# A change to a kernel

A Trainium2 kernel in raw Bass. Each change is traced through the code before it is run; then its result is given, and at the end why.

## The inputs

From the reference program:

~~~python
D_MODEL = 1024
BATCH = 1
SEQ = 512
DEPTH = 2
N_A_LAYERS = DEPTH // 2
N_B_LAYERS = DEPTH - N_A_LAYERS
CONV_WIDTH = 2 * D_MODEL
CONV_KERNEL = 31
N_HEADS = 16
QK_NOPE_DIM = 128
QK_ROPE_DIM = 64
V_HEAD_DIM = 128
KV_LORA_RANK = D_MODEL // 4
Q_LORA_RANK = D_MODEL // 2
ROPE_THETA = 10000.0
Q_BLOCK = 128
LN_EPS = 1e-5
RMS_EPS = 1e-6
MASK_VALUE = -1e30
kernel_name = "yoco_conformer_conv_mla_deepnorm"
_drawn_inputs = setup_inputs
def setup_inputs(seed: int = 0) -> dict:
    key = jax.random.key(seed)
    ks = jax.random.split(key, 20)
    f32 = jnp.float32
    beta = (8.0 * DEPTH) ** -0.25
    E = CONV_WIDTH
    HV = N_HEADS * V_HEAD_DIM
    def dense(k, shape, fan_in, scale=1.0):
        return jax.random.normal(k, shape, f32) * (scale * fan_in ** -0.5)
    def gain(k, shape):
        return 1.0 + 0.02 * jax.random.normal(k, shape, f32)
    def small(k, shape):
        return 0.02 * jax.random.normal(k, shape, f32)
    return {
        "x": jax.random.normal(ks[0], (BATCH, SEQ, D_MODEL), f32),
        "positions": jnp.broadcast_to(jnp.arange(SEQ, dtype=jnp.int32), (BATCH, SEQ)),
        "ln_g": gain(ks[1], (DEPTH, D_MODEL)),
        "ln_b": small(ks[2], (DEPTH, D_MODEL)),
        "a_w_in": dense(ks[3], (N_A_LAYERS, D_MODEL, 3 * E), D_MODEL),
        "a_b_in": small(ks[4], (N_A_LAYERS, 3 * E)),
        "a_conv_w": dense(ks[5], (N_A_LAYERS, CONV_KERNEL, E), CONV_KERNEL),
        "a_conv_b": small(ks[6], (N_A_LAYERS, E)),
        "a_norm_g": gain(ks[7], (N_A_LAYERS, E)),
        "a_norm_b": small(ks[8], (N_A_LAYERS, E)),
        "a_w_out": dense(ks[9], (N_A_LAYERS, E, D_MODEL), E, beta),
        "a_b_out": small(ks[10], (N_A_LAYERS, D_MODEL)),
        "kv_w_down": dense(ks[11], (D_MODEL, KV_LORA_RANK + QK_ROPE_DIM), D_MODEL),
        "kv_norm_g": gain(ks[12], (KV_LORA_RANK,)),
        "kv_w_uk": dense(ks[13], (KV_LORA_RANK, N_HEADS, QK_NOPE_DIM), KV_LORA_RANK),
        "kv_w_uv": dense(ks[14], (KV_LORA_RANK, N_HEADS, V_HEAD_DIM), KV_LORA_RANK),
        "b_w_in": dense(ks[15], (N_B_LAYERS, D_MODEL, Q_LORA_RANK + HV), D_MODEL),
        "b_q_norm_g": gain(ks[16], (N_B_LAYERS, Q_LORA_RANK)),
        "b_w_uq": dense(ks[17], (N_B_LAYERS, Q_LORA_RANK, N_HEADS, QK_NOPE_DIM + QK_ROPE_DIM), Q_LORA_RANK),
        "b_w_out": dense(ks[18], (N_B_LAYERS, HV, D_MODEL), HV, beta),
    }
def setup_inputs(seed=0):
    import zlib
    import numpy as np
    out = dict(_drawn_inputs(seed))
    spreads = {}
    factors = {'a_b_in': 8.0,
     'a_conv_b': 8.0,
     'a_norm_g': 8.0,
     'a_norm_b': 8.0,
     'a_b_out': 4.085,
     'kv_norm_g': 8.0,
     'b_q_norm_g': 8.0}
    for name, (base, spread) in spreads.items():
        noise = np.random.default_rng([zlib.crc32(name.encode()), seed]).standard_normal(out[name].shape)
        drawn = base * np.exp(spread * noise) if base else spread * noise
        out[name] = __import__('jax').numpy.asarray(drawn.astype(out[name].dtype))
    for name, factor in factors.items():
        out[name] = (out[name] * factor).astype(out[name].dtype)
    return out
~~~

## The kernel

This version passes the check below. Parts that the changes do not touch are left out, as marked.

~~~python
from contextlib import ExitStack
import numpy as np
import concourse.bass as bass
from concourse import mybir
F32 = mybir.dt.float32
F32R = mybir.dt.float32r
I32 = mybir.dt.int32
ALU = mybir.AluOpType
ACT = mybir.ActivationFunctionType
P = 128
BANK = 512
DEPTH = 2
D_MODEL = 1024
SEQ = 512
CONV_WIDTH = 2 * D_MODEL
TAPS = 31
PAD = TAPS - 1
N_HEADS = 16
NOPE = 128
ROPE = 64
V_DIM = 128
KV_RANK = D_MODEL // 4
Q_RANK = D_MODEL // 2
ALPHA = (2.0 * DEPTH) ** 0.25
# ... lines 25 to 30 left out
KD = D_MODEL // P
CT = CONV_WIDTH // P
RT = SEQ // P
KQ = Q_RANK // P
KV = KV_RANK // P
PAIRS = N_HEADS // 2
# ... lines 37 to 42 stand in the diff
LAT0 = OUT0 + CT
LATENTS = KV + 1 + KQ
ROPE_CHUNK = LAT0 + KV
BZ0 = LAT0 + LATENTS
FIN0 = BZ0 + N_HEADS
RAW_SLOTS = 2
SLOTS = 4
RESIDENT = SLOTS
UV = 0
QR = UV + KV * 2 * V_DIM
UK = QR + KQ * 2 * ROPE
QN = UK + KV * 2 * NOPE
BUNDLE = QN + KQ * 2 * NOPE
BUNDLE_PARTS = ((UV, UK), (UK, BUNDLE))
# ... lines 57 to 61 left out
V_QG = V_KVG + KV
V_ALL = V_QG + KQ
# ... lines 64 to 69 left out
def wait(eng, semaphore, value):
    if not isinstance(value, int) or value > 0:
        eng.wait_ge(semaphore, value)
def trunk_kernel(nc, x, positions, ln_g, ln_b, a_w_in, a_b_in, a_conv_w, a_conv_b, a_norm_g,
# ... lines 74 to 78 left out
    w_out_a = a_w_out.rearrange("a (k p) n -> (a k) p n", p=P)
    w_down = kv_w_down.rearrange("(k p) n -> p k n", p=P)
    w_in_b = b_w_in.rearrange("a (k p) n -> p (a k) n", p=P)
    w_out_b = b_w_out.rearrange("a (k p) n -> (a k) p n", p=P)
# ... lines 83 to 85 left out
    with ExitStack() as ctx:
# ... lines 87 to 94 left out
        def at(name, base, offset_words, shape, dtype=F32):
            return nc.alloc_sbuf_tensor_at(name, shape, dtype, offset=base + 4 * offset_words)
# ... lines 97 to 101 left out
        TILE = SEQ
        reg_x = region(8 * TILE)
        reg_xt = region(16 * TILE)
        reg_u = region(CT * (SEQ + PAD))
        reg_acc = region(CT * TILE)
        reg_z = region(CT * TILE)
# ... lines 108 to 119 left out
        bn = own("bn", [P, RT, HALVES, 6])
# ... lines 121 to 130 left out
        w_raw = [at(f"w_raw{i}", reg_w, i * CHUNK, [P, CHUNK]) for i in range(RAW_SLOTS)]
        w_hi = [at(f"w_hi{i}", reg_w, (RAW_SLOTS + i) * CHUNK, [P, CHUNK], F32R) for i in range(SLOTS)]
        w_lo = [at(f"w_lo{i}", reg_w, (RAW_SLOTS + SLOTS + i) * CHUNK, [P, CHUNK], F32R)
# ... lines 134 to 162 left out
        res = at("res", reg_xt, 0, [P, RT, D_MODEL])
        ln_rows = at("ln_rows", reg_xt, 8 * TILE, [P, 3, D_MODEL])
        ln_rows_b = at("ln_rows_b", reg_x, 0, [P, 2, D_MODEL])
# ... lines 166 to 184 left out
        gate = at("gate", reg_z, 0, [P, N_HEADS, SEQ])
# ... lines 186 to 191 left out
        qr_lo = at("qr_lo", reg_u, 15 * TILE, [P, SEQ], F32R)
        qr_stack = [[at(f"qr_stack{i}_{e}", reg_e, (2 * i + e) * TILE, [P, SEQ], F32R) for e in range(2)]
                    for i in range(2)]
        head_rows = (slice(0, ROPE), slice(ROPE, 2 * ROPE))
        bundle_raw = at("bundle_raw", reg_xt, 8 * TILE, [P, BUNDLE])
        prob_at = [0, 1, 3, 6]
        def bundle_tiles(name, slot, places):
            return [at(f"{name}{slot}_{n}", base, offset, [P, hi - lo], F32R)
                    for n, ((base, offset), (lo, hi)) in enumerate(zip(places, BUNDLE_PARTS))]
# ... lines 201 to 207 left out
        def piece(parts, lo, hi):
            n = 0 if hi <= UK else 1
            return parts[n][:, lo - BUNDLE_PARTS[n][0]:hi - BUNDLE_PARTS[n][0]]
        score_order = (3, 2, 1, 0)
        score_bank = (0, 3, 1, 0)
        turn_groups = ((3, ((3, 0),), 1), (1, ((1, 0),), 3), (2, ((2, 0), (0, 3 * P)), 4))
# ... lines 214 to 221 stand in the diff
        w_landed = [sem(f"w_landed{i}") for i in range(RAW_SLOTS)]
        w_hi_ready, w_lo_ready, w_used = sem("w_hi_ready"), sem("w_lo_ready"), sem("w_used")
        ident_ready, consts_ready = sem("ident_ready"), sem("consts_ready")
        vec_turned, taps_turned, vec_ready = sem("vec_turned"), sem("taps_turned"), sem("vec_ready")
        taps_hi_ready, taps_lo_ready, taps_ready = sem("taps_hi_ready"), sem("taps_lo_ready"), sem("taps_ready")
        x_turned, xt_hi_ready, xt_lo_ready = sem("x_turned"), sem("xt_hi_ready"), sem("xt_lo_ready")
        table_step, angles_ready, rope_ready = sem("table_step"), sem("angles_ready"), sem("rope_ready")
        evacuated = sem("evacuated")
# ... lines 230 to 238 left out
        var_ready, rstd_cols_ready, rstd_diag_ready, rstd_spread, rstd_ready, stat_step = (
            sem("var_ready"), sem("rstd_cols_ready"), sem("rstd_diag_ready"), sem("rstd_spread"), sem("rstd_ready"),
            sem("stat_step"))
        scaled, silu_done, gated, g_hi_ready, g_lo_ready = (
            sem("scaled"), sem("silu_done"), sem("gated"), sem("g_hi_ready"), sem("g_lo_ready"))
        res_landed, res_scaled, res_ready = sem("res_landed"), sem("res_scaled"), sem("res_ready")
        y_done, y_step, var_row_ready, rstd_row_ready, rstd_step, row_ready = (
            sem("y_done"), sem("y_step"), sem("var_row_ready"), sem("rstd_row_ready"),
# ... lines 247 to 260 left out
        scores_done, masked, neg_top_ready, exp_done, inv_ready, prob_ready = (
            sem("scores_done"), sem("masked"), sem("neg_top_ready"), sem("exp_done"),
            sem("inv_ready"), sem("prob_ready"))
        prob_turned, pt_hi_ready, pt_lo_ready, pv_done, gate_ready = (
            sem("prob_turned"), sem("pt_hi_ready"), sem("pt_lo_ready"), sem("pv_done"), sem("gate_ready"))
# ... lines 266 to 268 left out
        SHARED_TILE = 2
# ... lines 270 to 272 left out
        PROJ_BANK = (7, 5, 6, 7, 5, 5, 6)
# ... lines 274 to 288 left out
        def _(sp):
            def raw_free(c):
                wait(sp, w_hi_ready, c - RAW_SLOTS + 1)
                wait(sp, w_lo_ready, c - RAW_SLOTS + 1)
            def load_columns(slot, source, column):
                sp.dma_start(w_raw[slot][:].rearrange("p (k m) -> p k m", m=P),
                             source[:, :, bass.ds(column, P)]).then_inc(w_landed[slot], 16)
            def load_value_gate(j, first=0):
                for s in range(first, ROUND):
                    for w in range(2):
                        raw_free(2 * ROUND * j + 2 * s + w)
# ... lines 300 to 306 left out
            for row, vector, n in ((V_BIN, a_b_in, 3 * CT), (V_CONVB, a_conv_b, CT),
                                   (V_NG, a_norm_g, CT), (V_NB, a_norm_b, CT), (V_QG, b_q_norm_g, KQ)):
                sp.dma_start(vec_raw[row:row + n, :], vector.rearrange("a (n p) -> (a n) p", p=P)
                             ).then_inc(small_landed, 16)
            sp.dma_start(vec_raw[V_KVG:V_KVG + KV, :], kv_norm_g.rearrange("(n p) -> n p", p=P)
                         ).then_inc(small_landed, 16)
            sp.dma_start(freq[:], rope_freq).then_inc(small_landed, 16)
            sp.dma_start(pos_int[:], positions.broadcast_to([P, SEQ])).then_inc(small_landed, 16)
            load_value_gate(0, 1)
            with sp.Fori(1, ROUNDS) as j:
                load_value_gate(j)
            with sp.Fori(0, ROUNDS) as j:
# ... lines 319 to 336 stand in the diff
                if n < KV:
                    load_columns(c % 2, w_down, n * P)
                elif n == KV:
                    halves = w_raw[c % 2][:].rearrange("p (k b m) -> p b k m", b=2, m=ROPE)
                    for b in range(2):
                        sp.dma_start(halves[:, b], w_down[:, :, KV_RANK:KV_RANK + ROPE]
                                     ).then_inc(w_landed[c % 2], 16)
                else:
                    load_columns(c % 2, w_in_b, (n - KV - 1) * P)
            for i in range(ROUND):
                raw_free(BZ0 + i)
                load_columns((BZ0 + i) % 2, w_in_b, Q_RANK + i * P)
            sp.wait_ge(evacuated, OUT0 + KV + 1)
            for b in range(4):
                sp.dma_start(k_swap[32 * b:32 * b + 32, :], lat[32 * (b ^ 1):32 * (b ^ 1) + 32, KV, :]
                             ).then_inc(k_swapped, 16)
            with sp.Fori(1, ROUNDS - 1) as j:
                for s in range(ROUND):
                    raw_free(BZ0 + ROUND * j + s)
                    load_columns((BZ0 + s) % 2, w_in_b, Q_RANK + (ROUND * j + s) * P)
            def load_bundle(p):
                wait(sp, bundle_hi_ready, 2 * p)
                wait(sp, bundle_lo_ready, 2 * p)
                for off, source in ((UK, w_uk), (UV, w_uv)):
                    sp.dma_start(bundle_raw[:, off:off + KV * 2 * NOPE].rearrange("p (k m) -> p k m", k=KV),
                                 source[:, :, bass.ds(p * 2 * NOPE, 2 * NOPE)]).then_inc(bundle_landed, 16)
# ... lines 363 to 374 left out
            for i in range(N_HEADS - ROUND, N_HEADS):
                if i == N_HEADS - 2:
                    sp.wait_ge(lat_scaled, LATENTS)
                    load_bundle(0)
                raw_free(BZ0 + i)
# ... lines 380 to 388 left out
            with sp.Fori(0, PAIRS // 2 - 1) as i:
                for e in range(1, 3):
                    load_bundle(2 * i + e + 1)
                    swap_rotary(2 * i + e)
                    move_rotary_lo(2 * i + e, e % 2)
# ... lines 394 to 404 stand in the diff
                    sp.dma_start(ln_rows_b[:, 1, :], ln_b[1:2, :].broadcast_to([P, D_MODEL])
                                 ).then_inc(ln_rows_landed, 16)
            for r in range(RT):
                for half in range(HALVES):
                    cols = slice(half * BANK, (half + 1) * BANK)
                    sp.wait_ge(row_ready, HALVES * (RT + r) + half + 1)
                    sp.dma_start(out_rows[:, r, cols], res[:, r, cols]).then_inc(stored, 16)
            sp.wait_ge(stored, 16 * RT * HALVES)
        @block.gpsimd
        def _(pool):
# ... lines 415 to 426 left out
            def split_lo(c, raw, slot):
                pool.wait_ge(w_hi_ready, c + 1)
                wait(pool, w_used, c - SLOTS + 1)
                nc.gpsimd.tensor_tensor(w_lo[slot][:], w_raw[raw][:], w_hi[slot][:].bitcast(F32),
                                        ALU.subtract).then_inc(w_lo_ready, 1)
            def glu(t, slot):
                pool.wait_ge(evacuated, 2 * t + 2)
                nc.gpsimd.tensor_tensor(u[:, bass.ds(t, 1), PAD:].rearrange("p o n -> p (o n)"), val[slot][:], sig[slot][:],
                                        ALU.mult).then_inc(u_ready, 1)
# ... lines 436 to 454 left out
            def conv_matrices(j, part):
                pool.wait_ge(w_used, 2 * ROUND * j - 1)
                lo, hi = (0, TAPS // 2) if part == 0 else (TAPS // 2, TAPS)
                n = hi - lo
                taps = conv_w_hi[:, bass.ds(j * (ROUND * TAPS) - TAPS + lo, n)].bitcast(F32)
                nc.gpsimd.tensor_tensor(diag_hi[:, lo:hi, :],
                                        ident[:].unsqueeze(1).broadcast_to([P, n, P]),
                                        taps.unsqueeze(2).broadcast_to([P, n, P]),
                                        ALU.mult).then_inc(diag_hi_ready, 1)
            def conv_input_lo(j):
                pool.wait_ge(cu_hi_ready, j)
                nc.gpsimd.tensor_tensor(cu_lo[:], u[:, bass.ds(ROUND * j - 1, 1), :].rearrange("p o n -> p (o n)"),
                                        cu_hi[:].bitcast(F32), ALU.subtract).then_inc(cu_lo_ready, 1)
# ... lines 468 to 506 left out
            def turned_lo(q):
                r, half = q // 2, q % 2
                cut = (slice(None), slice(4 * half, 4 * half + 4), slice(r * P, (r + 1) * P))
                pool.wait_ge(ht_hi_ready, q + 1)
                pool.wait_ge(ht_copied, q + 1)
                nc.gpsimd.tensor_tensor(ht_lo[cut], ht_copy[:, q, :].rearrange("p (k n) -> p k n", k=4),
                                        ht_hi[cut].bitcast(F32), ALU.subtract).then_inc(ht_lo_pool, 1)
            def split_bundle_lo(p, slot, part):
                lo, hi = BUNDLE_PARTS[part]
# ... lines 516 to 555 left out
        def _(act):
# ... lines 557 to 585 left out
            def tap_times_u(k, slot):
# ... lines 587 to 589 left out
                nc.scalar.activation(tap_product[slot][:], u[:, SHARED_TILE, bass.ds(k, SEQ)],
                                     ACT.Identity if bias else ACT.Copy,
                                     scale=conv_w[:, bass.ds(k + SHARED_TILE * TAPS, 1)], **bias).then_inc(product_ready, 1)
            def conv_matrices(j, part):
                if part == 0:
                    act.wait_ge(w_used, 2 * ROUND * j - 1)
                for k in range(*((0, TAPS // 2) if part == 0 else (TAPS // 2, TAPS))):
                    nc.scalar.activation(
                        diag_lo[:, k, :], ident[:], ACT.Copy,
                        scale=conv_w_lo[:, bass.ds(j * (ROUND * TAPS) - TAPS + k, 1)].bitcast(F32)
# ... lines 600 to 709 left out
            def split_bundle_hi(p, slot, part):
                lo, hi = BUNDLE_PARTS[part]
# ... lines 712 to 715 left out
            def keep_rotary(p):
                act.wait_ge(proj_done, 7 * p + 1)
                wait(act, qr_lo_ready, 32 * p)
                nc.scalar.activation(qr_raw[:], bank[PROJ_BANK[0]][:], ACT.Copy).then_inc(qr_kept, 1)
            def rotary_hi(p, slot):
                act.wait_ge(qr_rotated, p + 1)
                for e in range(2):
                    rows = head_rows[e]
# ... lines 724 to 771 left out
            def transposed_hi(h):
                for g, (from_bank, group, _) in enumerate(turn_groups):
                    act.wait_ge(prob_turned, 3 * h + g + 1)
                    for b, first in group:
                        nc.scalar.activation(pt_hi[:, 0:b + 1, b * P:(b + 1) * P],
                                             bank[from_bank][:, first:first + (b + 1) * P].rearrange(
                                                 "p (k n) -> p k n", k=b + 1), ACT.Copy).then_inc(pt_hi_ready, 1)
            act.wait_ge(w_used, FIN0)
# ... lines 780 to 788 left out
            def head(g, s):
# ... lines 790 to 800 left out
                else:
                    keep_head(2 * g + s // 2, 1)
                    p = 2 * g + s // 2 + 1
                    if not isinstance(p, int) or p < PAIRS:
                        keep_rotary(p)
                        keep_values(p, (s // 2 + 1) % 2)
# ... lines 807 to 818 stand in the diff
            nc.vector.memset(vsum[:], 0.0).then_inc(sums_cleared, 1)
            for q in range(2 * RT):
                r, half = q // 2, q % 2
                dve.wait_ge(xt_hi_ready, q + 1)
                cut = (slice(None), slice(4 * half, 4 * half + 4), slice(r * P, (r + 1) * P))
                nc.vector.tensor_tensor(xt_lo[cut], bank[q % 4][:].rearrange("p (k n) -> p k n", k=4),
                                        xt_hi[cut].bitcast(F32), ALU.subtract).then_inc(xt_lo_ready, 1)
# ... lines 826 to 832 left out
            chained(nc.vector.tensor_scalar(angle[:], pos[:], freq[:, 0:1], None, ALU.mult))
            chained(nc.vector.tensor_scalar(turns[:], angle[:], 1.0 / TWO_PI, ROUNDER, ALU.mult, ALU.add))
            chained(nc.vector.tensor_scalar(turns[:], turns[:], -ROUNDER, None, ALU.add))
            for part in (PI_A, PI_B, PI_C):
                chained(nc.vector.scalar_tensor_tensor(out=angle[:], in0=turns[:], scalar=-part, in1=angle[:],
                                                       op0=ALU.mult, op1=ALU.add))
            chained(nc.vector.tensor_scalar(angle_c[:], angle[:], 0.5 * np.pi, None, ALU.add))
            chained(nc.vector.tensor_scalar(turns[:], angle_c[:], PI_SAFE, -TWO_PI, ALU.is_gt, ALU.mult))
            chained(nc.vector.tensor_tensor(angle_c[:], angle_c[:], turns[:], ALU.add))
            chained(nc.vector.tensor_scalar(angle_c[:], angle_c[:], PI_SAFE, -PI_SAFE, ALU.min, ALU.max))
            chained(nc.vector.tensor_scalar(angle[:], angle[:], PI_SAFE, -PI_SAFE, ALU.min, ALU.max))
            nc.vector.tensor_scalar(angle[:], angle[:], freq[:, 1:2], None, ALU.mult).then_inc(angles_ready, 1)
            dve.wait_ge(taps_hi_ready, 1)
            nc.vector.tensor_copy(conv_w[:], bank[4][:, 0:CT * TAPS]).then_inc(taps_ready, 1)
            nc.vector.tensor_tensor(conv_w_lo[:], bank[4][:, 0:CT * TAPS], conv_w_hi[:].bitcast(F32),
                                    ALU.subtract).then_inc(taps_lo_ready, 1)
            DVE_TILES = ROUND - 1
            def convolve(first, starts, done):
                taken, last_of, pos = [0] * len(starts), [0] * len(starts), 0
                while min(taken) < TAPS:
                    for i, begin in enumerate(starts):
# ... lines 854 to 859 left out
                        if k == 0:
                            dve.wait_ge(u_ready, t + 1)
                            nc.vector.tensor_scalar(acc_t, shifted, tap, vec[:, bass.ds(V_CONVB + t, 1)],
                                                    ALU.mult, ALU.add).then_inc(tap_done, 1)
                        else:
                            dve.wait_ge(tap_done, done + last_of[i])
                            nc.vector.scalar_tensor_tensor(out=acc_t, in0=shifted, scalar=tap, in1=acc_t,
                                                           op0=ALU.mult, op1=ALU.add).then_inc(tap_done, 1)
# ... lines 868 to 870 left out
            def add_to_csum(t, n):
                wait(dve, csum_done, n)
                nc.vector.tensor_tensor(csum[:], csum[:], acc[:, bass.ds(t, 1), :].rearrange("p o n -> p (o n)"),
                                        ALU.add).then_inc(csum_done, 1)
# ... lines 875 to 897 left out
            for t in range(CT + 2):
# ... lines 899 to 902 left out
                if t >= 2 and t % 2 == 0:
                    dve.wait_ge(squared, t - 1)
                    wait(dve, vsum_done, t // 2 - 1)
                    nc.vector.tensor_tensor(vsum[:], vsum[:], sq[(t - 2) % 4][:], ALU.add).then_inc(vsum_done, 1)
# ... lines 907 to 911 left out
            def refined_rstd(var, std, t, rstd, ready):
                stat(nc.vector.reciprocal(rstd, std))
                stat(nc.vector.tensor_tensor(t, rstd, rstd, ALU.mult))
                stat(nc.vector.tensor_tensor(t, t, var, ALU.mult))
                stat(nc.vector.tensor_scalar(t, t, -0.5, 1.5, ALU.mult, ALU.add))
                nc.vector.tensor_tensor(rstd, rstd, t, ALU.mult).then_inc(ready, 1)
            dve.wait_ge(var_done, 1)
            nc.vector.tensor_scalar(var_cols[:], bank[7][:, 0:RT], 1.0 / CONV_WIDTH, LN_EPS, ALU.mult, ALU.add
                                    ).then_inc(var_ready, 1)
            dve.wait_ge(rstd_cols_ready, 1)
            for b in range(RT):
                nc.vector.tensor_scalar(rstd_diag[:, b * P:(b + 1) * P], ident[:], rstd_cols[:, b:b + 1], None,
                                        ALU.mult).then_inc(rstd_diag_ready, 1)
            dve.wait_ge(rstd_ready, 1)
            dve.wait_ge(centered, CT)
            def gate_branch(t):
                dve.wait_ge(silu_done, t + 1)
                dve.wait_ge(evacuated, Z0 + t + 1)
                nc.vector.tensor_tensor(acc[:, t, :], acc[:, t, :], z_a[:, t, :], ALU.mult).then_inc(gated, 1)
            def branch_lo(t):
                dve.wait_ge(g_hi_ready, t + 1)
                nc.vector.tensor_tensor(g_lo[:, t, :], acc[:, t, :], g_hi[:, t, :].bitcast(F32), ALU.subtract
                                        ).then_inc(g_lo_ready, 1)
            for t in range(CT + 6):
                if t < CT:
                    nc.vector.tensor_tensor(acc[:, t, :], acc[:, t, :], rstd_a[:], ALU.mult).then_inc(scaled, 1)
                if 3 <= t < CT + 3:
# ... lines 939 to 957 stand in the diff
                    nc.vector.scalar_tensor_tensor(out=halves[half], in0=halves[half], scalar=mean_var[:, r, 0:1],
                                                   in1=rows[:, 0, cols[half]], op0=ALU.subtract, op1=ALU.mult
# ... lines 960 to 966 stand in the diff
            dve.wait_ge(res_ready, RT)
            def turned_lo(r):
                for q in (2 * r, 2 * r + 1):
                    cut = (slice(None), slice(4 * (q % 2), 4 * (q % 2) + 4), slice(r * P, (r + 1) * P))
                    dve.wait_ge(ht_hi_ready, q + 1)
# ... lines 972 to 978 stand in the diff
                instruction.then_inc(b_step, 1)
                bcount[0] += 1
                dve.wait_ge(b_step, bcount[0])
            dve.wait_ge(row_ready, 2 * RT)
            for which, tiles in ((0, range(KV)), (1, range(KV + 1, LATENTS))):
                for m in tiles:
                    dve.wait_ge(evacuated, OUT0 + m + 1)
                    if m == tiles[0]:
                        b_next(nc.vector.tensor_tensor(b_sum[:, which, :], lat[:, m, :], lat[:, m, :], ALU.mult))
                    else:
                        b_next(nc.vector.tensor_tensor(b_sq[:], lat[:, m, :], lat[:, m, :], ALU.mult))
                        b_next(nc.vector.tensor_tensor(b_sum[:, which, :], b_sum[:, which, :], b_sq[:], ALU.add))
            dve.wait_ge(k_swapped, 64)
            dve.wait_ge(rope_ready, 2)
            b_next(nc.vector.tensor_tensor(lat[:, KV, :], lat[:, KV, :], cos[:], ALU.mult))
            b_next(nc.vector.tensor_tensor(k_swap[:], k_swap[:], sin[:], ALU.mult))
            for which, rank in ((0, KV_RANK), (1, Q_RANK)):
                dve.wait_ge(b_sum_done, which + 1)
                nc.vector.tensor_scalar(b_var[:, which, :], bank[4 + which][:], 1.0 / rank, RMS_EPS,
                                        ALU.mult, ALU.add).then_inc(b_var_ready, 1)
            dve.wait_ge(b_std_ready, 1)
            dve.wait_ge(b_var_ready, 2)
            for which in range(2):
                refined_rstd(b_var[:, which, :], b_std[:, which, :], b_newton[:], b_rstd[:, which, :], b_rstd_ready)
                dve.wait_ge(b_rstd_ready, which + 1)
            for m in range(LATENTS):
                if m == KV:
                    nc.vector.tensor_tensor(lat[:, KV, :], lat[:, KV, :], k_swap[:], ALU.add).then_inc(lat_scaled, 1)
# ... lines 1007 to 1011 left out
            for m in range(LATENTS):
                dve.wait_ge(lat_hi_ready, m + 1)
                hi, lo = ((ckv_hi[:, m, :], ckv_lo[:, m, :]) if m < KV else (kr_hi[:], kr_lo[:]) if m == KV
                          else (cq_hi[:, m - KV - 1, :], cq_lo[:, m - KV - 1, :]))
                nc.vector.tensor_tensor(lo, lat[:, m, :], hi.bitcast(F32), ALU.subtract).then_inc(lat_lo_ready, 1)
            def mask_scores(h):
                for i, b in enumerate(score_order):
                    n = (b + 1) * P
                    dve.wait_ge(scores_done, RT * h + i + 1)
# ... lines 1021 to 1038 left out
            def rotary_lo(p, slot):
                for e in range(2):
                    rows = head_rows[e]
                    dve.wait_ge(qr_hi_ready, 2 * p + e + 1)
                    nc.vector.tensor_tensor(qr_lo[rows, :], qr_raw[rows, :], qr_stack[slot][e][rows, :].bitcast(F32),
                                            ALU.subtract).then_inc(qr_split, 1)
            def pair_lo(p, slot):
                for half in range(2):
                    dve.wait_ge(proj_hi_ready, 6 * p + half + 1)
                    cut = (slice(None), slice(2 * half, 2 * half + 2), slice(None))
                    nc.vector.tensor_tensor(v_lo[slot][cut], bank[PROJ_BANK[1 + half]][:].rearrange("p (t n) -> p t n", t=2),
                                            v_hi[slot][cut].bitcast(F32), ALU.subtract).then_inc(proj_lo_ready, 1)
            def head_lo(p, e):
                for n, (hi, lo) in enumerate(((k_hi, k_lo), (q_hi, q_lo))):
                    dve.wait_ge(proj_hi_ready, 6 * p + 2 + 2 * e + n + 1)
                    nc.vector.tensor_tensor(lo[e][:], bank[PROJ_BANK[3 + 2 * e + n]][:], hi[e][:].bitcast(F32),
                                            ALU.subtract).then_inc(proj_lo_ready, 1)
            def transposed_lo(h):
                n = 0
                for from_bank, group, _ in turn_groups:
                    n += len(group)
                    dve.wait_ge(pt_hi_ready, RT * h + n)
                    for b, first in group:
                        cut = (slice(None), slice(0, b + 1), slice(b * P, (b + 1) * P))
# ... lines 1063 to 1065 left out
            def gate_head(h):
                dve.wait_ge(pv_done, h + 1)
                tile = gate[:, bass.ds(h, 1), :].rearrange("p o n -> p (o n)")
                nc.vector.tensor_tensor(tile, bank[4][:], tile, ALU.mult).then_inc(gate_ready, 1)
            dve.wait_ge(consts_ready, 4)
            rotary_lo(0, 0)
            dve.wait_ge(w_used, FIN0)
# ... lines 1073 to 1094 left out
                    if not isinstance(p, int) or p < PAIRS:
                        pair_lo(p, (s // 2 + 1) % 2)
                transposed_lo(h)
            dve.wait_ge(evacuated, OUT0 + LATENTS + N_HEADS)
            heads_loop(dve, head)
            for k in range(CT):
# ... lines 1101 to 1111 stand in the diff
                last = None
                for n, (s_hi, s_lo, m_hi, m_lo) in enumerate(parts):
                    for m, (a, b) in enumerate(((s_lo, m_hi), (s_hi, m_lo), (s_hi, m_hi))):
                        last = nc.tensor.matmul(out_ap, a, b, start=(start and n == 0 and m == 0),
                                                stop=(stop and n == len(parts) - 1 and m == 2))
                return last
            pe.wait_ge(ident_ready, 2)
            for r in range(RT):
                pe.wait_ge(x_landed[r], 16)
                for half in range(2):
                    q = 2 * r + half
                    wait(pe, xt_lo_ready, q - 3)
                    for k in range(4):
                        last = nc.tensor.transpose(bank[q % 4][:, k * P:(k + 1) * P],
                                                   x_in[:, r, (4 * half + k) * P:(4 * half + k + 1) * P], ident[:])
                    last.then_inc(x_turned, 1)
            def small_transposes():
                pe.wait_ge(small_landed, 16 * SMALL_DMAS)
                for t in range(CT):
                    last = nc.tensor.transpose(bank[4][:, t * TAPS:(t + 1) * TAPS],
                                               taps_raw[:, t * P:(t + 1) * P], ident[0:TAPS, 0:TAPS])
                last.then_inc(taps_turned, 1)
                nc.tensor.transpose(bank[5][:, 0:V_ALL], vec_raw[:], ident[0:V_ALL, 0:V_ALL]
                                    ).then_inc(vec_turned, 1)
            def columns(c, slot, out_bank, bank_free, hi, lo):
                pe.wait_ge(w_hi_ready, c + 1)
                pe.wait_ge(w_lo_ready, c + 1)
                wait(pe, evacuated, bank_free)
                parts = [(w_hi[slot][:, k * P:(k + 1) * P], w_lo[slot][:, k * P:(k + 1) * P],
                          hi[:, k, :], lo[:, k, :]) for k in range(KD)]
                product(bank[out_bank][:], parts, True, True).then_inc(w_used, 1)
# ... lines 1143 to 1151 left out
            def convolve(j):
# ... lines 1153 to 1155 left out
                pe.wait_ge(evacuated, 2 * ROUND * j)
                parts = [(diag_hi[:, k, :], diag_lo[:, k, :], cu_hi[:, k:k + SEQ], cu_lo[:, k:k + SEQ])
                         for k in range(TAPS)]
                product(bank[6][:], parts, True, True).then_inc(pe_conv_done, 1)
# ... lines 1160 to 1163 left out
            for i in range(CT):
# ... lines 1165 to 1168 left out
                if i == VAR_AT:
                    pe.wait_ge(vsum_done, CT // 2)
                    pe.wait_ge(vsum_odd_done, CT // 2)
                    for b in range(RT):
                        for n, part in enumerate((vsum, vsum_odd)):
                            last = nc.tensor.matmul(bank[7][:, b:b + 1], part[:, b * P:(b + 1) * P], ones[:, 0:1],
                                                    start=n == 0, stop=n == 1)
                    last.then_inc(var_done, 1)
                if i == VAR_AT + 1:
                    pe.wait_ge(rstd_diag_ready, RT)
# ... lines 1179 to 1220 stand in the diff
                for k in range(4):
                    last = nc.tensor.transpose(bank[q][:, k * P:(k + 1) * P],
                                               res[:, r, (4 * half + k) * P:(4 * half + k + 1) * P], ident[:])
                    if q == 2 * (RT - 2) and k == 0:
                        last.then_inc(w_used, 1)
                last.then_inc(h_turned, 1)
            def turn_early(r, half):
                if (r, half) == (RT - 2, HALVES - 1):
                    turn_h(0)
                    turn_h(1)
                if (r, half) == (RT - 1, 0):
# ... lines 1232 to 1238 stand in the diff
            most, rest = slice(0, (RT - 1) * P), slice((RT - 1) * P, SEQ)
            def latent(n, cut):
                c = LAT0 + n
                pe.wait_ge(w_hi_ready, c + 1)
                pe.wait_ge(w_lo_ready, c + 1)
                parts = [(w_hi[c % SLOTS][:, k * P:(k + 1) * P], w_lo[c % SLOTS][:, k * P:(k + 1) * P],
                          ht_hi[:, k, cut], ht_lo[:, k, cut]) for k in range(KD)]
                return product(bank[n][:, cut], parts, True, True)
# ... lines 1247 to 1253 left out
            for n in range(2):
                latent(n, rest).then_inc(w_used, 1)
            for n in range(2, LATENTS):
                c = LAT0 + n
                columns(c, c % SLOTS, n % 4, OUT0 + n - 3 if n >= 4 else 0, ht_hi, ht_lo)
            def gate_round(j):
                for s in range(ROUND):
                    c = BZ0 + ROUND * j + s
                    columns(c, (BZ0 + s) % SLOTS, (LATENTS + s) % 4,
                            OUT0 + LATENTS + ROUND * j + s - 3, ht_hi, ht_lo)
            gate_round(0)
            for which in range(2):
                pe.wait_ge(b_step, SQUARE_STEPS[which])
# ... lines 1267 to 1270 left out
            def project_pair(p, slot):
                bh, bl = bundle_hi[slot], bundle_lo[slot]
                pe.wait_ge(bundle_lo_ready, 2 * p + 1)
                wait(pe, proj_lo_ready, 6 * p - 3)
                cols = [(QR + k * 2 * ROPE, QR + (k + 1) * 2 * ROPE) for k in range(KQ)]
                product(bank[PROJ_BANK[0]][:], [(piece(bh, *cols[k]), piece(bl, *cols[k]), cq_hi[:, k, :], cq_lo[:, k, :])
                                                for k in range(KQ)], True, True).then_inc(proj_done, 1)
                cols = [(UV + k * 2 * V_DIM, UV + (k + 1) * 2 * V_DIM) for k in range(KV)]
                for half in range(2):
                    wait(pe, proj_lo_ready, 6 * p - 1 + half)
                    for t in range(2):
                        cut = slice((2 * half + t) * P, (2 * half + t + 1) * P)
                        last = product(bank[PROJ_BANK[1 + half]][:, t * 2 * V_DIM:(t + 1) * 2 * V_DIM],
                                       [(ckv_hi[:, k, cut], ckv_lo[:, k, cut], piece(bh, *cols[k]), piece(bl, *cols[k]))
                                        for k in range(KV)], True, True)
                    last.then_inc(proj_done, 1)
            def project_head(p, e, slot):
# ... lines 1288 to 1293 left out
                cols = [(UK + k * 2 * NOPE + e * NOPE, UK + k * 2 * NOPE + (e + 1) * NOPE) for k in range(KV)]
# ... lines 1295 to 1298 left out
                cols = [(QN + k * 2 * NOPE + e * NOPE, QN + k * 2 * NOPE + (e + 1) * NOPE) for k in range(KQ)]
# ... lines 1300 to 1302 left out
            def scores(h, p, e, slot):
                pe.wait_ge(proj_lo_ready, 6 * p + 4 + 2 * e)
                half, stack = head_rows[e], qr_stack[slot][e]
                for i, b in enumerate(score_order):
                    n = (b + 1) * P
                    cut = slice(b * P, n)
                    if i in (0, 3):
                        wait(pe, masked, RT * h + (0, None, None, 1)[i])
                    else:
                        wait(pe, pt_lo_ready, RT * (h - 1) + i)
# ... lines 1313 to 1317 left out
                    nc.tensor.matmul(bank[score_bank[i]][:, 0:n], stack[:, cut], kr_hi[:, 0:n], start=False, stop=True
                                     ).then_inc(scores_done, 1)
            def turn(h):
                for to_bank, group, normalised in turn_groups:
                    pe.wait_ge(prob_ready, RT * h + normalised)
                    for b, first in group:
                        for k in range(b + 1):
                            last = nc.tensor.transpose(bank[to_bank][:, first + k * P:first + (k + 1) * P],
                                                       prob[:, (prob_at[b] + k) * P:(prob_at[b] + k + 1) * P],
                                                       ident[:])
                    last.then_inc(prob_turned, 1)
            def attend(h, e, slot):
                pe.wait_ge(pt_lo_ready, RT * (h + 1))
                wait(pe, gate_ready, h)
                cols = slice(e * V_DIM, (e + 1) * V_DIM)
                for k in range(RT):
                    last = product(bank[4][:, k * P:], [(v_hi[slot][:, k, cols], v_lo[slot][:, k, cols],
                                                        pt_hi[:, k, k * P:], pt_lo[:, k, k * P:])],
                                   k == 0, k == RT - 1)
                last.then_inc(pv_done, 1)
# ... lines 1338 to 1343 left out
            pe.wait_ge(evacuated, OUT0 + LATENTS + N_HEADS)
# ... lines 1345 to 1347 left out
            def head(g, s):
# ... lines 1349 to 1356 left out
                    attend(h - 1, (s - 1) % 2, ((s - 1) // 2) % 2)
                    project_head(2 * g + s // 2, 1, (s // 2) % 2)
                    p = 2 * g + s // 2 + 1
                    if not isinstance(p, int) or p < PAIRS:
                        project_pair(p, (s // 2 + 1) % 2)
# ... lines 1362 to 1369 stand in the diff
def kernel(**inputs):
    import numpy as _np
    import concourse.bacc as _bacc
    from concourse import mybir as _mybir
    from concourse.bass_utils import run_bass_kernel_spmd as _run
# ... lines 1375 to 1386 left out
~~~

## The check

Each version is built for the chip and then run in the instruction-level simulator with its race detector on. The run must end, and the outputs must be finite and agree with the reference within bounds. A version can fail by a data race, a semaphore race, a deadlock, NaN or inf, wrong values, a read of memory that it has not written, or a refusal by the build. The simulator fills memory that was never written with NaN and refuses most reads of bytes that still belong to an earlier tile. The race detector takes semaphore waits and drains, with what follows from them, as order. Queue order serves between TensorE's matmuls and transposes, except in the row-tile case below; on another engine it does not order a compute instruction's write after an earlier compute instruction's read, whatever the distance. It also counts as data races, when nothing orders them, two engines on one PSUM bank and 32-partition quadrant, reads included; two matmuls from different row tiles of one tiling mode into one bank and quadrant; and two Pool instructions in which different Q7 cores both read or both write the same 16 partitions, the cores being counted from each operand's start partition. A wait on an engine's compute instruction covers its earlier compute instructions. Most reads of SBUF or PSUM bytes last written under another tensor's name are refused, padding included.

## Change 1, to the kernel above

~~~diff
--- before.py
+++ after.py
@@ -37,6 +37,7 @@
 HALVES = D_MODEL // BANK
 ROUND = 4
 ROUNDS = CT // ROUND
+PASS = CT // HALVES
 CHUNK = KD * P
 Z0 = 2 * CT
 OUT0 = Z0 + CT
@@ -214,8 +215,8 @@
         prob = at("prob", reg_xt, 8 * TILE + BUNDLE, [P, 10 * P])
         pt_hi = at("pt_hi", reg_x, 0, [P, RT, SEQ], F32R)
         pt_lo = at("pt_lo", reg_x, 4 * TILE, [P, RT, SEQ], F32R)
-        fg_hi = [at(f"fg_hi{i}", reg_u, i * TILE, [P, SEQ], F32R) for i in range(4)]
-        fg_lo = [at(f"fg_lo{i}", reg_u, (4 + i) * TILE, [P, SEQ], F32R) for i in range(4)]
+        fg_hi = at("fg_hi", reg_u, 0, [P, N_HEADS, SEQ], F32R)
+        fg_lo = at("fg_lo", reg_z, 0, [P, N_HEADS, SEQ], F32R)
         bank = [ctx.enter_context(nc.psum_tensor(f"bank{i}", [P, BANK], F32)) for i in range(8)]
         x_landed = [sem(f"x_landed{r}") for r in range(RT)]
         small_landed = sem("small_landed")
@@ -319,18 +320,21 @@
                 for s in range(ROUND):
                     raw_free(Z0 + ROUND * j + s)
                     load_columns(s % 2, w_in_a, 2 * CONV_WIDTH + (ROUND * j + s) * P)
-            def load_output_a(k):
-                raw_free(OUT0 + k)
-                sp.dma_start(w_raw[k % 2][:], w_out_a[k]).then_inc(w_landed[k % 2], 16)
-            for k in range(SLOTS):
-                load_output_a(k)
+            def load_output(c0, n, source):
+                raw_free(c0 + n)
+                half, k = n // PASS, 2 * (n % PASS)
+                sp.dma_start(w_raw[(c0 + n) % 2][:].rearrange("p (k m) -> p k m", k=2),
+                             source[k:k + 2, :, half * BANK:(half + 1) * BANK].rearrange("k p m -> p k m")
+                             ).then_inc(w_landed[(c0 + n) % 2], 16)
+            for n in range(SLOTS):
+                load_output(OUT0, n, w_out_a)
             sp.wait_ge(w_used, OUT0)
             sp.dma_start(res[:], x_rows).then_inc(res_landed, 16)
             sp.dma_start(ln_rows[:, 0, :], ln_g[0:1, :].broadcast_to([P, D_MODEL])).then_inc(res_landed, 16)
             sp.dma_start(ln_rows[:, 1, :], ln_b[0:1, :].broadcast_to([P, D_MODEL])).then_inc(res_landed, 16)
             sp.dma_start(ln_rows[:, 2, :], a_b_out.broadcast_to([P, D_MODEL])).then_inc(res_landed, 16)
-            for k in range(SLOTS, CT):
-                load_output_a(k)
+            for n in range(SLOTS, CT):
+                load_output(OUT0, n, w_out_a)
             for n in range(LATENTS):
                 c = LAT0 + n
                 raw_free(c)
@@ -394,11 +398,9 @@
             swap_rotary(PAIRS - 1)
             move_rotary_lo(PAIRS - 1, (PAIRS - 1) % 2)
             sp.wait_ge(proj_done, 7 * (PAIRS - 1))
-            for k in range(CT):
-                c = FIN0 + k
-                raw_free(c)
-                sp.dma_start(w_raw[c % 2][:], w_out_b[k]).then_inc(w_landed[c % 2], 16)
-                if k == 1:
+            for n in range(CT):
+                load_output(FIN0, n, w_out_b)
+                if n == 1:
                     sp.wait_ge(pv_done, N_HEADS)
                     sp.dma_start(ln_rows_b[:, 0, :], ln_g[1:2, :].broadcast_to([P, D_MODEL])
                                  ).then_inc(ln_rows_landed, 16)
@@ -807,12 +809,14 @@
                     transposed_hi(h)
             heads_loop(act, head)
             act.wait_ge(proj_done, 7 * PAIRS)
-            for k in range(CT):
-                c = FIN0 + k
+            for n in range(CT):
+                c = FIN0 + n
                 split_hi(c, c % 2, c % SLOTS, landed_value(c))
-                act.wait_ge(gate_ready, k + 1)
-                wait(act, w_used, c - SLOTS + 1)
-                nc.scalar.activation(fg_hi[k % 4][:], gate[:, k, :], ACT.Copy).then_inc(g_hi_ready, 1)
+                for k in range(2 * n, min(2 * n + 2, CT)):
+                    act.wait_ge(gate_ready, k + 1)
+                    if k >= KQ + KQ + KV + KV:
+                        act.wait_ge(scores_done, RT * N_HEADS)
+                    nc.scalar.activation(fg_hi[:, k, :], gate[:, k, :], ACT.Copy).then_inc(g_hi_ready, 1)
         @block.vector
         def _(dve):
             nc.vector.memset(csum[:], 0.0).then_inc(sums_cleared, 1)
@@ -939,19 +943,26 @@
                     gate_branch(t - 3)
                 if t >= 6:
                     branch_lo(t - 6)
-            def row_norm(n, r, rows, scale, meanwhile=None):
+            HALF_STEPS, ROW_STEPS = 2, 4
+            PROJECTION_STEPS = RT * (HALF_STEPS + ROW_STEPS)
+            def keep_half(which, r, half, scale):
+                before = PROJECTION_STEPS * which + (HALF_STEPS * r if half == 0 else HALF_STEPS * RT + ROW_STEPS * r)
+                rows_half = res[:, r, half * BANK:(half + 1) * BANK]
+                dve.wait_ge(y_done, HALVES * RT * which + RT * half + r + 1)
+                nc.vector.scalar_tensor_tensor(out=rows_half, in0=rows_half, scalar=scale,
+                                               in1=bank[RT * half + r][:], op0=ALU.mult, op1=ALU.add
+                                               ).then_inc(y_step, 1)
+                dve.wait_ge(y_step, before + 1)
+                nc.vector.bn_stats(bn[:, r, half, :], rows_half).then_inc(y_step, 1)
+            def row_norm(which, r, rows, scale, meanwhile=None):
+                n = RT * which + r
+                before = PROJECTION_STEPS * which + HALF_STEPS * RT + ROW_STEPS * r
                 halves = [res[:, r, half * BANK:(half + 1) * BANK] for half in range(HALVES)]
                 cols = [slice(half * BANK, (half + 1) * BANK) for half in range(HALVES)]
-                for half in range(HALVES):
-                    dve.wait_ge(y_done, HALVES * n + half + 1)
-                    nc.vector.scalar_tensor_tensor(out=halves[half], in0=halves[half], scalar=scale,
-                                                   in1=bank[2 * r + half][:], op0=ALU.mult, op1=ALU.add
-                                                   ).then_inc(y_step, 1)
-                    dve.wait_ge(y_step, 6 * n + 2 * half + 1)
-                    nc.vector.bn_stats(bn[:, r, half, :], halves[half]).then_inc(y_step, 1)
+                keep_half(which, r, 1, scale)
                 if meanwhile:
                     meanwhile()
-                dve.wait_ge(y_step, 6 * n + 4)
+                dve.wait_ge(y_step, before + 2)
                 nc.vector.bn_aggr(mean_var[:, r, :], bn[:, r].rearrange("p a b -> p (a b)")).then_inc(var_row_ready, 1)
                 dve.wait_ge(var_row_ready, n + 1)
                 for half in range(HALVES):
@@ -960,7 +971,7 @@
                                                    ).then_inc(y_step, 1)
                 dve.wait_ge(rstd_row_ready, n + 1)
                 for half in range(HALVES):
-                    dve.wait_ge(y_step, 6 * n + 5 + half)
+                    dve.wait_ge(y_step, before + 3 + half)
                     nc.vector.scalar_tensor_tensor(out=halves[half], in0=halves[half], scalar=rstd_row[:, r, 1:2],
                                                    in1=rows[:, 1, cols[half]], op0=ALU.mult, op1=ALU.add
                                                    ).then_inc(row_ready, 1)
@@ -972,7 +983,9 @@
                     nc.vector.tensor_tensor(ht_lo[cut], bank[q][:].rearrange("p (k n) -> p k n", k=4),
                                             ht_hi[cut].bitcast(F32), ALU.subtract).then_inc(ht_lo_ready, 1)
             for r in range(RT):
-                row_norm(r, r, ln_rows, 1.0, (lambda: turned_lo(RT - 2)) if r == RT - 1 else None)
+                keep_half(0, r, 0, 1.0)
+            for r in range(RT):
+                row_norm(0, r, ln_rows, 1.0, (lambda: turned_lo(RT - 2)) if r == RT - 1 else None)
             turned_lo(RT - 1)
             bcount = [0]
             def b_next(instruction):
@@ -1101,11 +1114,13 @@
                 if k == 2:
                     gate_head(N_HEADS - 1)
                 dve.wait_ge(g_hi_ready, CT + k + 1)
-                nc.vector.tensor_tensor(fg_lo[k % 4][:], gate[:, k, :], fg_hi[k % 4][:].bitcast(F32), ALU.subtract
+                nc.vector.tensor_tensor(fg_lo[:, k, :], gate[:, k, :], fg_hi[:, k, :].bitcast(F32), ALU.subtract
                                         ).then_inc(g_lo_ready, 1)
+            for r in range(RT):
+                keep_half(1, r, 0, ALPHA)
             dve.wait_ge(ln_rows_landed, 32)
             for r in range(RT):
-                row_norm(RT + r, r, ln_rows_b, ALPHA)
+                row_norm(1, r, ln_rows_b, ALPHA)
         @block.tensor
         def _(pe):
             def product(out_ap, parts, start, stop):
@@ -1179,42 +1194,43 @@
                     nc.tensor.matmul(bank[7][:], ones[:], rstd_diag[:], start=True, stop=True).then_inc(rstd_spread, 1)
                 columns(Z0 + i, i % SLOTS, i % 4, Z0 + i - 3, xt_hi, xt_lo)
             def output_projection(c0, hi, lo, ring, banks_free, after=None):
-                def tile(k, r, half):
-                    c = c0 + k
+                def tile(n, k, r):
+                    slot, half = (c0 + n) % SLOTS, n // PASS
                     cut = slice(r * P, (r + 1) * P)
-                    cols = slice(half * BANK, (half + 1) * BANK)
-                    return product(bank[2 * r + half][:],
-                                   [(hi(k)[:, cut], lo(k)[:, cut], w_hi[c % SLOTS][:, cols], w_lo[c % SLOTS][:, cols])],
+                    cols = slice(k % 2 * BANK, (k % 2 + 1) * BANK)
+                    return product(bank[RT * half + r][:],
+                                   [(hi(k)[:, cut], lo(k)[:, cut], w_hi[slot][:, cols], w_lo[slot][:, cols])],
                                    k == 0, k == CT - 1)
-                def arrive(k):
-                    pe.wait_ge(w_hi_ready, c0 + k + 1)
-                    pe.wait_ge(w_lo_ready, c0 + k + 1)
-                    pe.wait_ge(g_lo_ready, ring * CT + k + 1)
-                for k in range(CT - RESIDENT):
-                    arrive(k)
-                    for r in range(RT):
-                        if k == 0 and r in banks_free:
-                            pe.wait_ge(*banks_free[r])
-                        for half in range(HALVES):
-                            last = tile(k, r, half)
-                    last.then_inc(w_used, 1)
+                def arrive(n):
+                    pe.wait_ge(w_hi_ready, c0 + n + 1)
+                    pe.wait_ge(w_lo_ready, c0 + n + 1)
+                for n in range(CT - RESIDENT):
+                    arrive(n)
+                    for k in (2 * (n % PASS), 2 * (n % PASS) + 1):
+                        if n < PASS:
+                            pe.wait_ge(g_lo_ready, ring * CT + k + 1)
+                        for r in range(RT):
+                            if k == 0 and RT * (n // PASS) + r in banks_free:
+                                pe.wait_ge(*banks_free[RT * (n // PASS) + r])
+                            last = tile(n, k, r)
+                            if n == PASS - 1 and k == CT - 1:
+                                last.then_inc(y_done, 1)
+                            if n == PASS and k == r == 0:
+                                last.then_inc(w_used, 1)
+                    if n != PASS - 1:
+                        last.then_inc(w_used, 1)
                 for r in range(RT):
-                    early = CT - 1 if r == 0 else CT - RESIDENT
-                    for half in range(HALVES):
-                        for k in range(CT - RESIDENT, early):
-                            if half == 0:
-                                arrive(k)
-                            tile(k, r, half)
-                    for half in range(HALVES):
-                        for k in range(early, CT):
-                            if r == half == 0:
-                                arrive(k)
-                            last = tile(k, r, half)
-                            if r == RT - 1 and half == HALVES - 1 and k < CT - 1:
-                                last.then_inc(w_used, 1)
-                        last.then_inc(y_done, 1)
-                        if after:
-                            after(r, half)
+                    for n in range(CT - RESIDENT, CT):
+                        if r == 0:
+                            arrive(n)
+                        for k in (2 * (n % PASS), 2 * (n % PASS) + 1):
+                            last = tile(n, k, r)
+                        if r == RT - 1 and n < CT - 1:
+                            last.then_inc(w_used, 1)
+                        if n == CT - 1:
+                            last.then_inc(y_done, 1)
+                        if after and (n - (CT - RESIDENT)) % 2 == 1:
+                            after(r, (n - (CT - RESIDENT)) // 2)
             def turn_h(q):
                 r, half = q // 2, q % 2
                 pe.wait_ge(row_ready, 2 * r + 2)
@@ -1232,7 +1248,7 @@
                     turn_h(2)
                     turn_h(3)
             output_projection(OUT0, lambda k: g_hi[:, k, :], lambda k: g_lo[:, k, :], 0,
-                              {0: (evacuated, OUT0 - 2), 1: (evacuated, OUT0), 3: (rstd_ready, 1)},
+                              {r: (evacuated, OUT0 - RT + 1 + r) for r in range(RT)} | {2 * RT - 1: (rstd_ready, 1)},
                               turn_early)
             turn_h(4)
             turn_h(5)
@@ -1362,8 +1378,8 @@
                 turn(h)
             heads_loop(pe, head)
             attend(N_HEADS - 1, (N_HEADS - 1) % 2, ((N_HEADS - 1) // 2) % 2)
-            output_projection(FIN0, lambda k: fg_hi[k % 4], lambda k: fg_lo[k % 4], 1,
-                              {2: (gate_ready, N_HEADS)})
+            output_projection(FIN0, lambda k: fg_hi[:, k, :], lambda k: fg_lo[:, k, :], 1,
+                              {RT: (gate_ready, N_HEADS)})
 INPUTS = ["x", "positions", "ln_g", "ln_b", "a_w_in", "a_b_in", "a_conv_w", "a_conv_b", "a_norm_g",
           "a_norm_b", "a_w_out", "a_b_out", "kv_w_down", "kv_norm_g", "kv_w_uk", "kv_w_uv", "b_w_in",
           "b_q_norm_g", "b_w_uq", "b_w_out"]
~~~

### Trace

Step 1. Hunks in order.
- `PASS = CT // HALVES` = 8.
- `fg_hi` becomes 16 tiles in `reg_u`. `fg_lo` becomes 16 tiles in `reg_z`, at the same offset as `gate`.
- `load_output` replaces `load_output_a` and the inline final load. Chunk n holds two k rows by 512 columns, and touches `w_raw` and `w_landed`.
- The ACT final loop makes two `fg_hi` tiles per chunk, drops its `w_used` wait and gains a `scores_done` wait.
- `keep_half` is split from `row_norm`; `y_step` and `y_done` are renumbered and the bank becomes `RT * half + r`.
- All half-0 keeps run before the rows in both projections; `fg_lo` indices change.
- `output_projection` runs half 0 then half 1; `w_used`, `y_done` and the `banks_free` keys change.

Step 2. Chunk contents. For n=0, half=0 and k=0; for n=7, k=14; for n=8, half=1 and k=0; for n=15, k=14. The destination `"p (k m) -> p k m", k=2` is [128,2,512] on a 1024-word slot, and the source permutes [2,128,512] to the same shape. Dim 0 is the partition on the SBUF side. In `tile`, `cols = slice(k % 2 * BANK, ...)` picks the matching 512 columns, and `half = n // PASS` agrees. Each chunk is one DMA of 16 on slot `(c0+n) % 2`, as before: 48 is even and 87 is odd, matching the consumer's `c % 2`.

Step 3. Does `w_used` still count one per chunk?
- n=0..6 give 7.
- n=7 skips it, because its last instruction carries `y_done`.
- `if n == PASS and k == r == 0` pays it on the first tile of n=8 (k=0, r=0), giving 8.
- The end of n=8 (k=1, r=3, another instruction) gives 9, and n=11 gives 12.
- In the resident loop at r=3, n=12, 13, 14 give 15. `turn_h(4)` with k=0 gives 16.

Matmuls complete in program order, so the late increment still covers chunk 7. Deadlock is the next question. `split_lo` of chunk 8 waits `c - SLOTS + 1` = c0+5, which n=4 pays. Chunk 11 needs c0+8, paid at n=8's first tile, which itself needs only chunk 8. Chunk 15 needs c0+12, paid by n=11. No cycle.

Step 4. Accumulation groups. `k == 0` starts at n=0 for banks 0..3 and at n=8 for banks 4..7; `k == CT - 1` stops at n=7 and n=15. In half 1, n=8..11 cover k=0..7 and the resident loop covers k=8..15 for each r. Each bank holds one group of full rows, so no `first_mm` clears another group's bits (the Trainium skill, PSUM page, says it clears the whole bank in the written quadrants).

Step 5. Bank reuse in layer A. Bank r was last used by `columns(Z0 + i)` with i=12+r, evacuated at count 45+r, and `OUT0 - RT + 1 + r` = 45+r. Bank 7 is key 7, `(rstd_ready, 1)`. Banks 4, 5 and 6 have no own wait. By n=8 PE has passed `g_lo_ready` = 16, and those branches follow DVE's `rstd_ready` and `centered` waits, so the convolution and statistics readers are behind it. Closed more strongly than by the printed dict.

Step 6. Bank reuse in the final projection. Banks 0..3 held scores and turned probabilities. `attend(15)` waits `pt_lo_ready` ≥ 64, which follows ACT's `pt_hi_ready`, and `turn(15)` waited `prob_ready`. Bank 4 is key `RT` with `gate_ready` 16, met by `gate_head(15)`. Banks 5..7 held projections, read before `proj_lo_ready`, which `scores(15)` waited on. No collision appears.

Step 7. `y_done`. At n=7, k=15, r=0..3 yield 1..4. In the resident loop, n=15 yields 5..8 by r. `keep_half` waits `8*which + 4*half + r + 1`: (0,0)→1, (3,0)→4, (0,1)→5, (3,1)→8. During half-0 keeps PE writes banks 4..7, or a higher bank of 0..3, so bank r is not shared.

Step 8. `y_step`. Half-0 keeps begin at 0, 2, 4, 6 and end at 8. Row r begins at 8+4r, adds two in `keep_half` and two in the mean subtraction; `bn_aggr` waits before+2, and the last operations wait before+3 and before+4. Row 3 ends at 24 = `PROJECTION_STEPS`. At each wait only that many increments have been issued, all by DVE, so no later increment can satisfy it early. `var_row_ready` and `rstd_row_ready` keep n = 4*which + r. Half-0 statistics sit in `bn[:, r, half, :]`, distinct per row, and the before+2 wait covers them.

Step 9. `turn_h` against the new bank map. `turn_h(0)` and `turn_h(1)` write banks 0 and 1 at the hook (2,1), reached with n=15, and wait for `row_ready` 2. All half-0 keeps come before any row, so those banks are drained. `turn_h(2)` and `turn_h(3)` come at (3,0), n=13, needing row 1, whose matmuls were issued earlier. `turn_h(4)` writes bank 4, drained in row 0, and waits row 2. `turn_h(7)` on bank 7 waits `row_ready` 8. DVE's row 3 runs `turned_lo(2)` in `meanwhile`, needing `turn_h(4)` and `turn_h(5)`, which need only `row_ready` 6; no circle. Early `w_used` increments at r=3 come no later relative to the hooks than before.

Step 10. `fg_lo` over `gate`: could a gate tile vanish before use? Tile k is read by ACT, which posts `g_hi_ready` CT+k+1. DVE waits for it, then reads `gate[:, k, :]` and writes `fg_lo[:, k, :]` at exactly those addresses in one `tensor_tensor`. That is elementwise at equal offset, and two inputs exclude the two-port split mode the Trainium skill's VectorE page warns of. `gate_head(15)` runs at k=2 and touches tile 15, which becomes `fg_lo` only at k=15. No later read uses the name `gate`.

Step 11. `fg_hi` spans 8192 of the 8672 words of `reg_u`. `act.wait_ge(proj_done, 7 * PAIRS)` ends projection reads of `cq` and `ckv`. From k=12, `scores_done` ≥ 64 is added. Tile 15 is `qr_lo`: `scores` consumes the stack its DMA fills. The placements of tiles 8..14 and the scores' wait on that DMA are left out; the threshold KQ+KQ+KV+KV = 12 matches the projection operands' sizes, and nothing printed contradicts it. `scores_done` cannot block, since scores precede `attend(15)` and the output on PE.

Step 12. ACT order. n=0..7 make k=0..15. Assuming the partly hidden `split_hi` waits `w_used` as `split_lo` does, n=7 needs FIN0+4, hence tiles to k=7, already made by n=3. The dropped ring wait is moot, since each tile has its own bytes. SP's `pv_done` wait after n=1 depends on PE work before chunk 0. `ln_rows_landed` is waited before the rows, and the half keeps do not read those rows.

Step 13. Weighing. No fault was found in counts, banks or aliases. The riskiest new access is the ACT write of `fg_hi` tiles 12..15 over attention buffers, closed by `act.wait_ge(scores_done, RT * N_HEADS)`; next is `fg_lo` over `gate`, closed by `dve.wait_ge(g_hi_ready, CT + k + 1)`. The forecast is a pass, with residual doubt on the unseen `reg_u` layout.

Verdict before the run: it passes the check (chance of passing: 87 in 100).

### Result

The version passed the check. It also gave the right result on a Trainium2 chip.

## Why change 1 passed

A near version failed with a data race:

~~~text
RaceCondition: Single-core race (core 0)
WRITE(w_raw0_70) without proper synchronization with prior op READ(w_raw0_70) which is Activation instruction #593, but this WRITE is only synchronized with Activation instructions through #590. The current op is SDMA packets on HWDGE queue of SP (qSPDynamicHW) engines 0,1,2,3,4,5,6,7,8,9,10,11,12,13,14,15 (#209 on engine 0).
Prior Instruction I-2702 : ACT Activation wait:S[w_used]>=85 out=[dt.float32r@w_hi0_72_set:[[1024, 128], [1, 1024]]] in=[dt.float32@w_raw0_70_set:[[1024, 128], [1, 1024]], 0, 1, 0] func=ActivationFunctionType.Copy  update:S[w_hi_ready]++1
[cut]
~~~

From that version to this one:

~~~diff
--- before.py
+++ after.py
@@ -324,7 +324,7 @@
                 raw_free(c0 + n)
                 half, k = n // PASS, 2 * (n % PASS)
-                sp.dma_start(w_raw[n % 2][:].rearrange("p (k m) -> p k m", k=2),
+                sp.dma_start(w_raw[(c0 + n) % 2][:].rearrange("p (k m) -> p k m", k=2),
                              source[k:k + 2, :, half * BANK:(half + 1) * BANK].rearrange("k p m -> p k m")
-                             ).then_inc(w_landed[n % 2], 16)
+                             ).then_inc(w_landed[(c0 + n) % 2], 16)
             for n in range(SLOTS):
                 load_output(OUT0, n, w_out_a)
~~~

The easiest break was the raw weight slot. OUT0 is 48 and FIN0 is 87, so one shared loader meets an even base and an odd one. The consumer takes slot `c % 2` in `split_hi(c, c % 2, c % SLOTS, landed_value(c))`; the loader matches it with `w_raw[(c0 + n) % 2]` and the same index on `w_landed`. `raw_free(c0 + n)` waits for `w_hi_ready` and `w_lo_ready` at c-1, which frees chunks up to c-2: enough only when chunk c-1 sits in the other slot.

The near version used `n % 2`. For FIN0 that reverses the slots. The named reader waits `w_used` >= 85 and writes `w_hi0`: 85 = c-3 gives c = 88, and 88 % 4 = 0. It reads `w_raw0`, the slot of 88 % 2. The blamed write is likely n = 2, chunk 89: `raw_free(89)` covers chunks only through 87, so the read for chunk 88 is unordered. In the base 48, `n % 2` agrees by parity. The rule comes from the code, and the message shows the broken order.

The wider buffers hold too: `act.wait_ge(scores_done, RT * N_HEADS)` guards late `fg_hi` tiles, and `g_hi_ready` guards `fg_lo` over `gate`.

The trace in hindsight. The forecast was right. Step 2 decided it: "48 is even and 87 is odd, matching the consumer's `c % 2`" names exactly the parity that the near version broke, though step 13 ranked other accesses as riskier. One sentence of step 8 is false, without effect on the verdict: at the `before + 3` wait both mean subtractions, hence `before + 4` increments, have already been issued; the wait still serves because VectorE runs its queue in order, so the first increment to arrive is the first half's. Recounted: `w_used` 7, 8, 9, 12, 15, 16; bank waits 45+r; `y_step` 8 then 24; 8192 of 8672 words; threshold 12. Step 11 rested on unseen placements of the attention operands in `reg_u`, and step 5 partly on unseen uses of banks 4 to 6; the pass settles both for this check, and the chip run gave the right result. Step 12 assumed the `split_hi` wait; the near message's `w_used` >= 85 for chunk 88 bears it out.

To carry over. When two loops are merged into one loader with a base argument, check the slot parity of each base: the loader's slot and semaphore index must equal the consumer's, and the free-wait must cover the chunk last in that slot.
